# A change to a kernel

A Trainium2 kernel in Tile. Each change is traced through the code before it is run; then its result is given, and at the end why.

## The inputs

From the reference program:

~~~python
D_MODEL = 1024
BATCH = 1
SEQ = 256
DEPTH = 1
N_MEM = 256
EPS = 1e-6
GLA_HEADS = 4
GLA_DK = D_MODEL // 16
GLA_DV = D_MODEL // 8
GLA_RANK = 16
GLA_GATE_NORMALIZER = 16.0
GLA_CHUNK = 64
MOBA_HEADS = 4
MOBA_DH = D_MODEL // 16
MOBA_BLOCK = 256
MOBA_TOPK = 3
MOBA_QBLOCK = 128
MEM_HEADS = 4
MEM_DH = D_MODEL // 16
GLA_QK_W = GLA_HEADS * GLA_DK
GLA_V_W = GLA_HEADS * GLA_DV
MOBA_W = MOBA_HEADS * MOBA_DH
MEM_W = MEM_HEADS * MEM_DH
D_MIX = GLA_V_W + MOBA_W + MEM_W
IN_SPLITS = (GLA_QK_W, GLA_QK_W, GLA_V_W, GLA_V_W, GLA_RANK, MOBA_W, MOBA_W, MOBA_W, MEM_W)
D_IN = sum(IN_SPLITS)
N_GROUPS = 4
EXPERTS_PER_GROUP = 8
N_EXPERTS = N_GROUPS * EXPERTS_PER_GROUP
MOE_TOPK = 2
MOE_FF = D_MODEL // 2
MOE_BLOCK = 128
kernel_name = 'hymba_gla_moba_mem_hmoe_layer'
_drawn_inputs = setup_inputs
def setup_inputs(seed: int = 0) -> dict:
    key = jax.random.key(seed)
    ks = jax.random.split(key, 24)
    L = DEPTH
    def nrm(k, shape, fan_in):
        return jax.random.normal(k, shape, jnp.float32) * fan_in ** -0.5
    def gain(k, shape):
        return 1.0 + 0.02 * jax.random.normal(k, shape, jnp.float32)
    return {
        'x': jax.random.normal(ks[0], (BATCH, SEQ, D_MODEL), jnp.float32),
        'mem': jax.random.normal(ks[1], (BATCH, N_MEM, D_MODEL), jnp.float32),
        'attn_norm_g': gain(ks[2], (L, D_MODEL)),
        'mem_norm_g': gain(ks[3], (L, D_MODEL)),
        'w_in': nrm(ks[4], (L, D_MODEL, D_IN), D_MODEL),
        'w_gla_gk': nrm(ks[5], (L, GLA_RANK, GLA_QK_W), GLA_RANK),
        'b_gla_gk': 0.1 * jax.random.normal(ks[6], (L, GLA_QK_W), jnp.float32),
        'gla_out_norm_g': gain(ks[7], (L, GLA_DV)),
        'moba_q_norm_g': gain(ks[8], (L, MOBA_DH)),
        'moba_k_norm_g': gain(ks[9], (L, MOBA_DH)),
        'w_mem_kv': nrm(ks[10], (L, D_MODEL, 2 * MEM_W), D_MODEL),
        'mem_q_norm_g': gain(ks[11], (L, MEM_DH)),
        'mem_k_norm_g': gain(ks[12], (L, MEM_DH)),
        'w_out': nrm(ks[13], (L, D_MIX, D_MODEL), D_MIX),
        'ffn_norm_g': gain(ks[14], (L, D_MODEL)),
        'w_router_group': nrm(ks[15], (L, D_MODEL, N_GROUPS), D_MODEL),
        'b_router_group': 0.01 * jax.random.normal(ks[16], (L, N_GROUPS), jnp.float32),
        'w_router_expert': nrm(ks[17], (L, N_GROUPS, D_MODEL, EXPERTS_PER_GROUP), D_MODEL),
        'b_router_expert': 0.01 * jax.random.normal(ks[18], (L, N_GROUPS, EXPERTS_PER_GROUP), jnp.float32),
        'w_gate': nrm(ks[19], (L, N_EXPERTS, D_MODEL, MOE_FF), D_MODEL),
        'w_up': nrm(ks[20], (L, N_EXPERTS, D_MODEL, MOE_FF), D_MODEL),
        'w_down': nrm(ks[21], (L, N_EXPERTS, MOE_FF, D_MODEL), MOE_FF),
    }
def setup_inputs(seed=0):
    import zlib
    import numpy as np
    out = dict(_drawn_inputs(seed))
    spreads = {}
    factors = {'mem_norm_g': 8.0,
     'gla_out_norm_g': 25.131,
     'moba_q_norm_g': 29.929,
     'moba_k_norm_g': 29.432,
     'mem_q_norm_g': 8.0,
     'mem_k_norm_g': 8.0,
     'b_router_group': 62.178,
     'b_router_expert': 25.006,
     'b_gla_gk': 2.903,
     'ffn_norm_g': 8.0}
    for name, (base, spread) in spreads.items():
        noise = np.random.default_rng([zlib.crc32(name.encode()), seed]).standard_normal(out[name].shape)
        drawn = base * np.exp(spread * noise) if base else spread * noise
        out[name] = jnp.asarray(drawn.astype(out[name].dtype))
    for name, factor in factors.items():
        out[name] = (out[name] * factor).astype(out[name].dtype)
    return out
~~~

## The kernel

This version passes the check below. Parts that the changes do not touch are left out, as marked.

~~~python
from contextlib import ExitStack
import numpy as np
import concourse.bass as bass
import concourse.tile as tile
from concourse import mybir
from concourse.masks import make_identity
F32 = mybir.dt.float32
F32R = mybir.dt.float32r
BF16 = mybir.dt.bfloat16
I32 = mybir.dt.int32
U32 = mybir.dt.uint32
AF = mybir.ActivationFunctionType
# ... lines 13 to 15 left out
P = 128
T = 256
NT = T // P
D = 1024
KD = D // P
FF = 512
KF = FF // P
NE = 32
# ... lines 24 to 26 left out
NBLK = 16
EPS = 1e-6
BIG = 1e30
RING = 17
W4 = 4
LATE = 3
H4 = 4
SLOPES = [2.0 ** (-8.0 * (h + 1) / H4) for h in range(H4)]
def layer(tc, x, mem, attn_norm_g, mem_norm_g, w_in, w_gla_gk, b_gla_gk, gla_out_norm_g,
# ... lines 36 to 39 left out
    with ExitStack() as ctx:
        const = ctx.enter_context(tc.tile_pool(name="const", bufs=1))
        keep = ctx.enter_context(tc.tile_pool(name="keep", bufs=1))
        oh_pool = ctx.enter_context(tc.tile_pool(name="oh", bufs=2))
        ring = ctx.enter_context(tc.tile_pool(name="ring", bufs=RING))
        psum = ctx.enter_context(tc.tile_pool(name="psum", bufs=1, space=PSUM))
        fctx = ctx.enter_context(ExitStack())
        stage = fctx.enter_context(tc.tile_pool(name="stage", bufs=2))
        work = fctx.enter_context(tc.tile_pool(name="work", bufs=4))
        small = fctx.enter_context(tc.tile_pool(name="small", bufs=2))
        load = nc.sync.dma_start
        def bank(tag, name):
            return psum.tile([P, 512], F32, tag=tag, name=name, bufs=4 if tag == "mm" else 2)
        def slot(name, dtype=F32):
            return ring.tile([P, 2048], dtype, tag="chunk", name=name)
        def chunk(src, name, shape, v=None):
            v = slot(name) if v is None else v
            if len(shape) == 2:
                v = v.rearrange("p (a b) -> p a b", a=shape[0])
            else:
                v = v.rearrange("p (a b c) -> p a b c", a=shape[0], b=shape[1])
            load(out=v, in_=src)
            return v
        def load_rows(src, t, name):
# ... lines 64 to 73 stand in the diff
        nc.gpsimd.memset(mhalf, -0.5)
        hT = [slot(f"hT{n}", F32R).rearrange("p (a b) -> p a b", a=KD) for n in range(2)]
# ... lines 76 to 122 stand in the diff
        posm = keep.tile([P, NT, NE], F32, name="posm")
        gates = keep.tile([P, NT, NE], F32, name="gates")
        blk_pos = keep.tile([P, NT, NBLK], F32, name="blk_pos")
        blk_gate = keep.tile([P, NT, NBLK], F32, name="blk_gate")
        blk_e = keep.tile([P, NBLK], F32, name="blk_e")
        blk_n = keep.tile([P, 1], I32, name="blk_n")
        cur = keep.tile([P, 1], F32, name="cur")
        tot = keep.tile([P, NE], F32, name="tot")
        dec = keep.tile([P, 8], F32, name="dec")
        def batch_onehot(b):
            oh = oh_pool.tile([P, NT, EB, C], F32, name=f"oh{b}", tag="oh")
            nc.vector.tensor_tensor(oh, iota_s.unsqueeze(1).unsqueeze(1).to_broadcast([P, NT, EB, C]),
                                    posm[:, :, EB * b:EB * b + EB].unsqueeze(3).to_broadcast([P, NT, EB, C]),
                                    op=ALU.is_equal)
            return oh
        def rstd_of(ss, n, width, name):
            ms = small.tile([P, n], F32, name="ms_" + name, tag="ms")
            nc.vector.tensor_scalar(ms, ss, 1.0 / width, EPS, op0=ALU.mult, op1=ALU.add)
            r = small.tile([P, n], F32, name="rs_" + name, tag="rs")
            nc.gpsimd.tensor_tensor(r, ms, mhalf[:, 0:n], op=ALU.pow)
            return r
        def split(src, hi, lo):
            nc.scalar.copy(hi, src)
            nc.vector.tensor_tensor(lo, src, hi.bitcast(F32), op=ALU.subtract)
        PASSES = ((0, 0), (0, 1), (1, 0))
        def split_w(src, name):
            n = src.shape[1]
# ... lines 150 to 179 stand in the diff
            for _, k in pattern:
                n *= k
            ti = scr[:, 0:n]
            nc.gpsimd.iota(ti, pattern=pattern, base=base, channel_multiplier=cm)
            nc.gpsimd.tensor_copy(dst, ti)
            return dst
        iota_s = iota(const.tile([P, C], F32, name="iota_s"), [[1, C]], base=1)
        iota_b = iota(const.tile([P, P], F32, name="iota_b"), [[1, P]], base=1)
        iota_e = iota(const.tile([P, NE], F32, name="iota_e"), [[1, NE]])
        iota_g = iota(const.tile([P, NE], F32, name="iota_g"), [[1, 4], [0, 8]])
        amask = const.tile([P, P], I32, name="amask")
        nc.gpsimd.memset(amask, 1)
        nc.gpsimd.affine_select(out=amask, in_=amask, pattern=[[1, P]], base=0, channel_multiplier=-1,
                                compare_op=ALU.is_ge, fill=0)
        nc.gpsimd.memset(amask[0:64, 64:128], 0)
        ltri = const.tile([P, P], BF16, name="ltri")
        nc.gpsimd.memset(ltri, 1.0)
        nc.gpsimd.affine_select(out=ltri, in_=ltri, pattern=[[1, P]], base=-1, channel_multiplier=-1,
# ... lines 198 to 260 stand in the diff
            qn = work.tile([P, 512], F32, name="qn_" + name, tag="w2")[:, 0:64 * n]
            nc.scalar.activation(qn, ps, AF.Square)
            ss = small.tile([P, n], F32, name="ss_" + name, tag="ss")
            nc.vector.tensor_reduce(ss, qn.rearrange("p (a b) -> p a b", b=64), axis=AX.X, op=ALU.add)
            r = rstd_of(ss, n, 64, name)
            nc.vector.tensor_tensor(qn.rearrange("p (a b) -> p a b", b=64), ps.rearrange("p (a b) -> p a b", b=64),
                                    r.unsqueeze(2).to_broadcast([P, n, 64]), op=ALU.mult)
            return qn
        def heads_T(qns, n, g0, dst, name):
            for t, qn in enumerate(qns):
                pt = bank("tr", f"ptn_{name}{t}").rearrange("p (a b) -> p a b", a=4)
                for j in range(n // 2):
                    nc.tensor.transpose(pt[:, j], qn[:, P * j:P * j + P], ident)
                a = n // 4
                nc.vector.tensor_tensor(dst[:, :, P * t:P * t + P].rearrange("p (a b) c -> p a b c", a=a),
                                        pt[:, 0:n // 2].rearrange("p (a b) c -> p a b c", a=a),
                                        graw[:, g0:g0 + a].unsqueeze(2).unsqueeze(3).to_broadcast([P, a, 2, P]),
                                        op=ALU.mult)
# ... lines 279 to 330 stand in the diff
            pe = work.tile([P, 4, T], F32, name="pe_" + name, tag="w4", bufs=W4)
            if mask_t is not None:
                sm = pe
                rel = work.tile([P, T], F32, name=f"rel{t}", tag="w2")
                iota(rel, [[-1, T]], base=P * t, cm=1)
                nc.gpsimd.affine_select(out=rel, in_=rel, pattern=[[-1, T]], base=P * t, channel_multiplier=1,
                                        compare_op=ALU.is_ge, fill=BIG * 1e3)
                for h in range(H4):
                    nc.vector.scalar_tensor_tensor(sm[:, h, 0:n], rel[:, 0:n], -8.0 * SLOPES[h],
                                                   sc[h % 2][:, h // 2], op0=ALU.mult, op1=ALU.add)
                nc.vector.tensor_reduce(nm, sm[:, :, 0:n], axis=AX.X, op=ALU.max, negate=True)
                srcs = [sm[:, h, 0:n] for h in range(H4)]
            else:
                for par in range(2):
                    nc.vector.tensor_reduce(nm[:, par:4:2], sc[par], axis=AX.X, op=ALU.max, negate=True)
                srcs = [sc[h % 2][:, h // 2] for h in range(H4)]
            nc.vector.tensor_scalar(nm, nm, 0.125, None, op0=ALU.mult)
            for h in range(H4):
                nc.scalar.activation(pe[:, h, 0:n], srcs[h], AF.Exp, bias=nm[:, h:h + 1], scale=0.125,
                                     accum_out=den[:, h:h + 1])
            rd = small.tile([P, 4], F32, name="rd_" + name, tag="rd")
            nc.vector.reciprocal(rd, den)
            for h in range(H4):
                nc.vector.tensor_scalar(pe[:, h, 0:n], pe[:, h, 0:n], rd[:, h:h + 1], None, op0=ALU.mult)
            for jb in range(n // P):
                pt = bank("tr", f"ptp_{name}{jb}").rearrange("p (a b) -> p a b", a=4)
                for h in range(H4):
                    nc.tensor.transpose(pt[:, h], pe[:, h, P * jb:P * jb + P], ident)
                nc.scalar.copy(pT[:, jb, :, P * t:P * t + P], pt)
        def scores(qT, kT, t, n, name):
            ps = [bank("at", f"ps_{name}{par}").rearrange("p (a b) -> p a b", a=2)[:, :, 0:n] for par in range(2)]
            for pr in range(2):
                for par in range(2):
                    s = slice(64 * par, 64 * par + 64)
                    nc.tensor.matmul(ps[par][:, pr], qT[s, pr, P * t:P * t + P], kT[s, pr, 0:n], start=True, stop=True)
            return ps
        def pv(vals, pT, causal, k0, name):
            for pr in range(2):
                po = bank("at", f"po_{name}{pr}")[:, 0:T]
                for jb in range(NT):
                    j0 = P * jb if causal else 0
                    for par in range(2):
                        h = 2 * pr + par
                        d = slice(64 * par, 64 * par + 64)
                        nc.tensor.matmul(po[d, j0:T], vals[:, jb, 64 * h:64 * h + 64], pT[:, jb, h, j0:T],
                                         start=(jb == 0), stop=(jb == 1), skip_group_check=True)
                split(po, mix[1][:, 0, k0 + pr], mix[1][:, 1, k0 + pr])
        mbP = keep.tile([P, NT, H4, T], F32, name="mbP", tag="xn")
# ... lines 379 to 390 stand in the diff
            po = bank("mm", f"po_g{t}")
            for h in range(H4):
                nc.tensor.matmul(po[:, P * h:P * h + P], aT[h % 2][:, 2 * t + h // 2], vg[:, t, P * h:P * h + P],
                                 start=(h == 0), stop=False, skip_group_check=True)
            for pr in range(2):
                for cc in range(2):
                    c = 2 * t + cc
                    if c > 0:
                        nc.tensor.matmul(po[64 * cc:64 * cc + 64, 256 * pr:256 * pr + 256],
                                         qd[:, pr, 64 * c:64 * c + 64], st[c][:, pr], start=False, stop=True,
                                         skip_group_check=True)
            po_g.append(po)
        on = [sg1[:, 512 + 512 * t:1024 + 512 * t] for t in range(NT)]
        for t in range(NT):
            sq = work.tile([P, 512], F32, name=f"sq_g{t}", tag="w2")
            nc.scalar.activation(sq, po_g[t], AF.Square)
            ss = small.tile([P, 4], F32, name=f"ss_g{t}", tag="ss")
            nc.vector.tensor_reduce(ss, sq.rearrange("p (a b) -> p a b", b=P), axis=AX.X, op=ALU.add)
            r = rstd_of(ss, 4, P, f"g{t}")
# ... lines 410 to 416 stand in the diff
            softmax_T(scores(mqT, mkT, t, T, f"mm{t}"), T, None, mmP, t, f"mm{t}")
        for t, ps in enumerate(proj(w_r, hT, "p_r")):
            rs = work.tile([P, 512], F32, name=f"rs{t}", tag="w2")
            nc.scalar.activation(rs, ps, AF.Silu)
            nc.vector.tensor_tensor(on[t], on[t], rs, op=ALU.mult)
            pt = bank("tr", f"pt_g{t}").rearrange("p (a b) -> p a b", a=4)
            for h in range(H4):
                nc.tensor.transpose(pt[:, h], on[t][:, P * h:P * h + P], ident)
            tg = work.tile([P, 4, P], F32, name=f"tg_g{t}", tag="w2")
            nc.scalar.activation(tg, pt, AF.Copy, scale=gno)
# ... lines 427 to 433 stand in the diff
            wp = split_w(w_o[(k // 2 + 2) % 4][:, k % 2:k % 2 + 1], name)
            for t in ts:
                for half in range(2):
                    for n, (a, b) in enumerate(PASSES):
                        nc.tensor.matmul(po[t][half], mix[k // 4][:, a, k % 4, P * t:P * t + P],
                                         wp[b][:, 0, 512 * half:512 * half + 512],
# ... lines 440 to 456 stand in the diff
            xT = stage.tile([P, KD, P], F32, name=f"xT{t}", tag="hi")
# ... lines 458 to 470 stand in the diff
            return v.to_broadcast([P, NT, n])
        iota_e2, iota_g2 = (v.unsqueeze(1).to_broadcast([P, NT, NE]) for v in (iota_e, iota_g))
        gm = sm_tile([P, NT, 8], "gm")
        gi = sm_tile([P, NT, 8], "gi", U32)
        for t in range(NT):
            nc.vector.max(gm[:, t], lg[:, t, 0:8])
            nc.vector.max_index(gi[:, t], gm[:, t], lg[:, t, 0:8])
# ... lines 478 to 482 left out
        nc.vector.scalar_tensor_tensor(le, pen, -BIG, lg[:, :, 8:40], op0=ALU.mult, op1=ALU.add)
# ... lines 484 to 495 left out
        nc.vector.tensor_tensor(sel, s0, s1, op=ALU.add)
        pp = bank("at", "pp")
        nc.tensor.matmul(pp[:, 0:32], ltri, sel[:, 0], start=True, stop=True)
        nc.tensor.matmul(pp[:, 32:64], ones, sel[:, 0], start=True, stop=False)
        nc.tensor.matmul(pp[:, 32:64], ltri, sel[:, 1], start=False, stop=True)
        nc.vector.scalar_tensor_tensor(posm, pp[:, 0:64].rearrange("p (a b) -> p a b", a=NT), 1.0, sel,
# ... lines 502 to 508 stand in the diff
        den = sm_tile([P, NT], "dng")
        ex4 = sm_tile([P, NT, 4], "ex4")
        exl = sm_tile([P, NT, NE], "exl")
        for t in range(NT):
            nc.scalar.activation(ex4[:, t], lg[:, t, 0:4], AF.Exp, bias=ng[:, t, 0:1], accum_out=den[:, t:t + 1])
            nc.scalar.activation(exl[:, t], le[:, t], AF.Exp, bias=ng[:, t, 1:2])
        nc.vector.tensor_tensor(exl, exl, sel, op=ALU.mult)
        den2 = sm_tile([P, NT], "den2")
        nc.vector.tensor_reduce(den2, exl, axis=AX.X, op=ALU.add)
        nc.vector.tensor_tensor(den2, den2, den, op=ALU.mult)
        nc.vector.reciprocal(den, den2)
        nc.vector.tensor_tensor(gates, exl, wide(den.unsqueeze(2), NE), op=ALU.mult)
        pt = bank("at", "ptot")
        nc.tensor.matmul(pt[:, 0:32], ones, sel[:, 0], start=True, stop=False)
# ... lines 523 to 530 stand in the diff
        def gather(oh, name):
            xg = ex.tile([P, KD, P], F32, name="xg_" + name, tag="xg", bufs=1)
            pgs = [bank("tr", f"pg_{name}{q}").rearrange("p (a b) -> p a b", a=4) for q in range(2)]
            for t in range(NT):
                for q in range(2):
                    for j in range(4):
                        nc.tensor.matmul(pgs[q][:, j], xn[:, t, 4 * q + j], oh[:, t], start=(t == 0 and j == 0),
                                         stop=(t == NT - 1), skip_group_check=True)
            for q in range(2):
                nc.vector.tensor_tensor(xg[:, 4 * q:4 * q + 4], pgs[q],
                                        g_ffn[:, 4 * q:4 * q + 4].unsqueeze(2).to_broadcast([P, 4, P]), op=ALU.mult)
            return xg
        def swiglu_T(pg, pu, name):
            sg = ex.tile([P, FF], F32, name="sg_" + name, tag="sg", bufs=1)
            nc.scalar.activation(sg, pg, AF.Silu)
            nc.vector.tensor_tensor(sg, sg, pu, op=ALU.mult)
            ph = bank("tr", "ph_" + name).rearrange("p (a b) -> p a b", a=4)
# ... lines 548 to 552 left out
        def spread(ohg, name):
            ps = bank("tr", "pst_" + name)[:, 0:T]
# ... lines 555 to 559 left out
        def combine(sT, pdn, name, cols):
# ... lines 561 to 563 left out
            for t in range(NT):
                pc = bank("at", f"pc_{name}{t}{cols}")[:, 0:n]
# ... lines 566 to 576 left out
        tiles = {}
# ... lines 578 to 600 left out
        def batch(b, final=False):
# ... lines 602 to 631 left out
            else:
                prefetch(len(loads))
                for c in range(8):
# ... lines 635 to 643 left out
                    if c in (3, 5, 6, 7):
                        c0 = {3: 0, 5: 4}.get(c, c) * P
# ... lines 646 to 648 left out
        def overflow_blocks():
# ... lines 650 to 662 left out
            shp = [P, NBLK, NE]
# ... lines 664 to 688 left out
        def overflow():
            nblk = nc.values_load(blk_n[0:1, 0:1], min_val=0, max_val=NBLK)
            with tc.For_i(0, nblk, 1):
# ... lines 692 to 715 left out
                for i in range(KD):
                    for w, ps in ((w_gate, pg), (w_up, pu)):
                        wt = ex.tile([P, 1, FF], F32, name="ovw", tag="y", bufs=2)
                        src = w[0, bass.ds(e, 1)].rearrange("e (p i) f -> p e i f", i=KD)
# ... lines 720 to 723 left out
                for i in range(KF):
                    for half in range(2):
                        wt = ex.tile([P, 1, FF], F32, name="ovw", tag="y", bufs=2)
                        src = w_down[0, bass.ds(e, 1)].rearrange("e (i p) n -> p e i n", p=P)
# ... lines 728 to 742 left out
def kernel(**inputs):
# ... lines 744 to 747 left out
    for name in _INS:
        a = np.ascontiguousarray(inputs[name])
        arrays[f"in_{name}_dram"] = a
        args.append(nc.dram_tensor(f"in_{name}_dram", a.shape, mybir.dt.from_np(a.dtype), kind="ExternalInput").ap())
    args.append(nc.dram_tensor("out_0_dram", (1, T, D), F32, kind="ExternalOutput").ap())
# ... lines 753 to 756 left out
~~~

## The check

Each version is built for the chip and then run in the instruction-level simulator with its race detector on. The run must end, and the outputs must be finite and agree with the reference within bounds. A version can fail by a data race, a semaphore race, a deadlock, NaN or inf, wrong values, a read of memory that it has not written, or a refusal by the build. The simulator fills memory that was never written with NaN and refuses most reads of bytes that still belong to an earlier tile. Tile gives a tile its slot at its first write; tiles of one tag take their slots in the order in which the code first writes them, while other ready work may be reordered; a deadlock over slots is found when the kernel is built.

## Change 1, to the kernel above

~~~diff
--- before.py
+++ after.py
@@ -64,10 +64,6 @@
             r = work.tile([P, D], F32, name=name, tag="w4", bufs=W4)
             load(out=r, in_=src[0, P * t:P * t + P])
             return r
-        def load_p8(src, name):
-            t = const.tile([P, KD], F32, name=name)
-            load(out=t, in_=src[0].rearrange("(p i) -> p i", i=KD))
-            return t
         ident = const.tile([P, P], F32, name="ident")
         make_identity(nc, ident)
         mhalf = const.tile([P, 8], F32, name="mhalf")
@@ -76,47 +72,57 @@
         memT = [slot(f"memT{n}", F32R).rearrange("p (a b) -> p a b", a=KD) for n in range(2)]
         sg0, sg1, sh0, sh1 = slot("sg0"), slot("sg1"), slot("sh0"), slot("sh1")
         mix = [slot(f"mix{n}", F32R).rearrange("p (a b c) -> p a b c", a=2, b=4) for n in range(2)]
-        nc.vector.memset(sg0, 0.0)
-        nc.vector.memset(sg1, 0.0)
-        for s in (sh0, sh1):
+        for s in (sg0, sg1, sh0, sh1):
             nc.gpsimd.memset(s[:, 0:1], 0.0)
         for s in [m[:, 0, 0, 0:2] for m in mix] + [m[:, 0, 0:2] for m in hT + memT]:
             nc.gpsimd.memset(s.bitcast(F32), 0.0)
-        win = w_in[0].rearrange("(p i) e -> p i e", i=KD)
+        win = w_in[0].rearrange("(i p) e -> p i e", p=P)
+        def win_half(src, c0, name, h):
+            return chunk(src[:, 4 * h:4 * h + 4, c0:c0 + 512], f"{name}{h}", (4, 512))
         def win_chunk(src, c0, name):
-            return [chunk(src[:, 4 * h:4 * h + 4, c0:c0 + 512], f"{name}{h}", (4, 512)) for h in range(2)]
+            return [win_half(src, c0, name, h) for h in range(2)]
+        def load_gain(g, name):
+            t = work.tile([P, D], F32, name=name, tag="w4", bufs=W4)
+            load(out=t, in_=g[0:1, :].broadcast_to([P, D]))
+            return t
         x2 = keep.tile([P, NT, D], F32, name="x2")
-        for t in range(NT):
-            load(out=x2[:, t], in_=x[0, P * t:P * t + P])
-        g_attn = load_p8(attn_norm_g, "g_attn")
+        load(out=x2[:, 0], in_=x[0, 0:P])
+        g_attn = load_gain(attn_norm_g, "g_attn")
+        load(out=x2[:, 1], in_=x[0, P:T])
+        w_mb = win_chunk(win, 1552, "w_mb")
         wlr = const.tile([P, KD, 16], F32, name="wlr")
         load(out=wlr, in_=win[:, :, 1536:1552])
-        w_qk = win_chunk(win, 0, "w_qk")
+        w_qk = [win_half(win, 0, "w_qk", 0)]
+        mems = [load_rows(mem, 0, "mem0")]
+        w_qk.append(win_half(win, 0, "w_qk", 1))
         wgk = work.tile([16, 256], F32, name="wgk", tag="w2")
         load(out=wgk, in_=w_gla_gk[0])
         bgk = const.tile([P, 2], F32, name="bgk")
         load(out=bgk, in_=b_gla_gk[0].rearrange("(n p) -> p n", p=P))
+        mems.append(load_rows(mem, 1, "mem1"))
+        g_mem = load_gain(mem_norm_g, "g_mem")
         graw = const.tile([P, 4], F32, name="graw")
         for c, g in enumerate((moba_q_norm_g, moba_k_norm_g, mem_q_norm_g, mem_k_norm_g)):
             for half in range(2):
-                load(out=graw[64 * half:64 * half + 64, c:c + 1], in_=g[0].rearrange("(p o) -> p o", o=1))
-        w_mb = win_chunk(win, 1552, "w_mb")
-        g_mem = load_p8(mem_norm_g, "g_mem")
+                nc.gpsimd.dma_start(out=graw[64 * half:64 * half + 64, c:c + 1], in_=g[0].rearrange("(p o) -> p o", o=1))
         w_v = win_chunk(win, 512, "w_v")
-        g_ffn = load_p8(ffn_norm_g, "g_ffn")
         gno = const.tile([P, 1], F32, name="gno")
         load(out=gno, in_=gla_out_norm_g[0].rearrange("(p o) -> p o", o=1))
+        g_ffn = const.tile([P, KD], F32, name="g_ffn")
+        load(out=g_ffn, in_=ffn_norm_g[0].rearrange("(p i) -> p i", i=KD))
+        w_kv = win_chunk(w_mem_kv[0].rearrange("(i p) e -> p i e", p=P), 0, "w_kv")
         wr = const.tile([P, KD, 40], F32, name="wr")
         nc.gpsimd.memset(wr[:, :, 4:8], 0.0)
-        load(out=wr[:, :, 0:4], in_=w_router_group[0].rearrange("(p i) g -> p i g", i=KD))
+        load(out=wr[:, :, 0:4], in_=w_router_group[0].rearrange("(i p) g -> p i g", p=P))
         for g in range(4):
-            load(out=wr[:, :, 8 + 8 * g:16 + 8 * g], in_=w_router_expert[0, g].rearrange("(p i) e -> p i e", i=KD))
+            load(out=wr[:, :, 8 + 8 * g:16 + 8 * g], in_=w_router_expert[0, g].rearrange("(i p) e -> p i e", p=P))
         br = const.tile([P, 40], F32, name="br")
         nc.gpsimd.memset(br[:, 4:8], -BIG)
         load(out=br[:, 0:4], in_=b_router_group[0:1, :].broadcast_to([P, 4]))
         load(out=br[:, 8:40], in_=b_router_expert.rearrange("l g e -> l (g e)").broadcast_to([P, 32]))
+        gfn = const.tile([P, KD], F32, name="gfn")
+        load(out=gfn, in_=ffn_norm_g[0].rearrange("(i p) -> p i", p=P))
         w_e = win_chunk(win, 2064, "w_e")
-        w_kv = win_chunk(w_mem_kv[0].rearrange("(p i) e -> p i e", i=KD), 0, "w_kv")
         w_r = win_chunk(win, 1024, "w_r")
         w_o = [chunk(w_out[0, 256 * c:256 * c + 256].rearrange("(k p) n -> p k n", p=P), f"w_o{c}", (2, D))
                for c in (2, 3, 0, 1)]
@@ -150,30 +156,26 @@
             parts = [stage.tile([P, n, 1024 // n], F32R, name=f"{name}_{k}", tag=k) for k in ("hi", "lo")]
             split(src, *parts)
             return parts
-        def norm(src, name):
+        def norm(src, g, name):
             junk = work.tile([P, D], BF16, name="junk_" + name, tag="w2")
             ss = small.tile([P, 1], F32, name="ss_" + name, tag="ss")
             nc.scalar.activation(junk, src, AF.Square, accum_out=ss)
             r = rstd_of(ss, 1, D, name)
-            xh = work.tile([P, KD, P], F32, name="xh_" + name, tag="w4", bufs=W4)
-            nc.vector.tensor_scalar(xh, src.rearrange("p (q i) -> p i q", i=KD), r, None, op0=ALU.mult)
+            xh = work.tile([P, D], F32, name="xh_" + name, tag="w4", bufs=W4)
+            nc.vector.scalar_tensor_tensor(xh, src, r, g, op0=ALU.mult, op1=ALU.mult)
             return xh
-        def norm_T(xh, t, g, dst, name):
+        def norm_T(xh, t, dst, name):
             for q in range(2):
                 pt = bank("tr", f"pt_{name}{q}").rearrange("p (a b) -> p a b", a=4)
                 for j in range(4):
-                    nc.tensor.transpose(pt[:, j], xh[:, 4 * q + j], ident)
-                tg = work.tile([P, 4, P], F32, name=f"tg_{name}{q}", tag="w2")
-                nc.vector.tensor_tensor(tg, pt, g[:, 4 * q:4 * q + 4].unsqueeze(2).to_broadcast([P, 4, P]), op=ALU.mult)
-                split(tg, *(d[:, 4 * q:4 * q + 4, P * t:P * t + P] for d in dst))
+                    nc.tensor.transpose(pt[:, j], xh[:, 512 * q + P * j:512 * q + P * j + P], ident)
+                split(pt, *(d[:, 4 * q:4 * q + 4, P * t:P * t + P] for d in dst))
+        xhs = [norm(x2[:, t], g_attn, f"x{t}") for t in range(NT)]
+        for t in range(NT):
+            norm_T(xhs[t], t, hT, f"x{t}")
         cmask = const.tile([P, 8, 64], BF16, name="cmask")
-        nc.vector.memset(cmask, 1.0)
-        nc.vector.memset(cmask[:, :, 0:1], 0.0)
-        wl = work.tile([P, KD, P], F32, name="wl", tag="w4", bufs=W4)
-        nc.vector.memset(wl, 0.0)
-        xhs = [norm(x2[:, t], f"x{t}") for t in range(NT)]
-        for t in range(NT):
-            norm_T(xhs[t], t, g_attn, hT, f"x{t}")
+        nc.gpsimd.memset(cmask, 1.0)
+        nc.gpsimd.memset(cmask[:, :, 0:1], 0.0)
         scr = const.tile([P, T], I32, name="scr")
         def iota(dst, pattern, base=0, cm=0):
             n = 1
@@ -198,63 +200,15 @@
                                 compare_op=ALU.is_ge, fill=0.0)
         ones = const.tile([P, P], BF16, name="ones")
         nc.gpsimd.memset(ones, 1.0)
-        pqk = [bank("mm", f"pqk{n}").rearrange("p (a b) -> p a b", a=2) for n in range(2)]
-        for pc in range(4):
-            wp = split_w(w_qk[pc // 2][:, 2 * (pc % 2):2 * (pc % 2) + 2], f"wqk{pc}")
-            for ii in range(2):
-                i = 2 * pc + ii
-                for m in range(4):
-                    for n, (a, b) in enumerate(PASSES):
-                        nc.tensor.matmul(pqk[m // 2][:, m % 2], wp[b][:, ii, P * m:P * m + P], hT[a][:, i],
-                                         start=(i == 0 and n == 0 and m % 2 == 0), stop=(i == KD - 1 and n == 2),
-                                         skip_group_check=True)
-        nc.vector.tensor_copy(wl[:, :, 0:16], wlr)
-        wl2 = split_w(wl, "wl")
-        plr = bank("at", "plr")[:, 0:T]
-        for i in range(KD):
-            for n, (a, b) in enumerate(PASSES):
-                nc.tensor.matmul(plr, wl2[b][:, i], hT[a][:, i], start=(i == 0 and n == 0),
-                                 stop=(i == KD - 1 and n == 2))
-        lrT = work.tile([16, T], F32, name="lrT", tag="w2")
-        nc.scalar.copy(lrT, plr[0:16])
-        pz = bank("at", "pz").rearrange("p (a b) -> p a b", a=2)
-        for pr in range(2):
-            nc.tensor.matmul(pz[:, pr], wgk[:, P * pr:P * pr + P], lrT, start=True, stop=True)
-        pq, pk = pqk
-        shp = sh0.rearrange("p (n a b) -> p n a b", n=4, a=2)
-        zabs, gl = shp[:, 0], shp[:, 1]
-        for pr in range(2):
-            nc.scalar.activation(zabs[:, pr], pz[:, pr], AF.Abs, bias=bgk[:, pr:pr + 1])
-            nc.vector.tensor_scalar(gl[:, pr], pz[:, pr], bgk[:, pr:pr + 1], 0.0, op0=ALU.add, op1=ALU.min)
-        nc.scalar.activation(zabs, zabs, AF.Exp, scale=-1.0)
-        nc.scalar.activation(zabs, zabs, AF.Ln, bias=1.0)
-        nc.vector.tensor_tensor(gl, gl, zabs, op=ALU.subtract)
-        cumf, leftf = shp[:, 2], shp[:, 3]
-        cum = cumf.rearrange("p a (c b) -> p (a c) b", b=64)
-        left = leftf.rearrange("p a (c b) -> p (a c) b", b=64)
-        nc.vector.tensor_tensor_scan(cumf.rearrange("p a b -> p (a b)"), cmask.rearrange("p a b -> p (a b)"),
-                                     gl.rearrange("p a b -> p (a b)"), 0.0, op0=ALU.mult, op1=ALU.add)
-        e1 = work.tile([P, 2, T], F32, name="e1", tag="w2")
-        nc.scalar.activation(e1, cumf, AF.Exp, scale=1.0 / 16)
-        nc.vector.tensor_copy(dec, e1.rearrange("p a (c b) -> p (a c) b", b=64)[:, :, 63])
-        e2, e3 = zabs, gl
-        nc.scalar.activation(e2, cumf, AF.Exp, scale=-1.0 / 16)
-        nc.vector.tensor_tensor(left, cum[:, :, 63:64].to_broadcast([P, 8, 64]), cum, op=ALU.subtract)
-        nc.scalar.activation(e3, leftf, AF.Exp, scale=1.0 / 16)
-        qd, ki, ke = [
-            sg0[:, 512 * n:512 * n + 512].rearrange("p (a b) -> p a b", a=2) for n in range(3)]
-        nc.vector.scalar_tensor_tensor(qd, pq, 0.125, e1, op0=ALU.mult, op1=ALU.mult)
-        nc.vector.tensor_tensor(ki, pk, e2, op=ALU.mult)
-        nc.vector.tensor_tensor(ke, pk, e3, op=ALU.mult)
         def proj(wc, src, name):
             ps = [bank("mm", f"{name}{t}") for t in range(NT)]
-            for pc in range(4):
-                wp = split_w(wc[pc // 2][:, 2 * (pc % 2):2 * (pc % 2) + 2], f"{name}w{pc}")
-                for ii in range(2):
-                    i = 2 * pc + ii
-                    for t in range(NT):
+            for h in range(2):
+                wps = [split_w(wc[h][:, 2 * c:2 * c + 2], f"{name}w{h}{c}") for c in range(2)]
+                for t in range(NT):
+                    for ii in range(4):
+                        i = 4 * h + ii
                         for n, (a, b) in enumerate(PASSES):
-                            nc.tensor.matmul(ps[t], src[a][:, i, P * t:P * t + P], wp[b][:, ii],
+                            nc.tensor.matmul(ps[t], src[a][:, i, P * t:P * t + P], wps[ii // 2][b][:, ii % 2],
                                              start=(i == 0 and n == 0), stop=(i == KD - 1 and n == 2))
             return ps
         def head_norm(ps, n, name):
@@ -279,52 +233,68 @@
         mbT = sh1[:, 0:1024].rearrange("p (a b) -> p a b", a=4)
         vg = sh1[:, 1024:2048].rearrange("p (a b) -> p a b", a=NT)
         mbn = [head_norm(ps, 8, f"mb{t}") for t, ps in enumerate(proj(w_mb, hT, "p_mb"))]
-        for t in range(NT):
-            norm_T(norm(load_rows(mem, t, f"mem{t}"), f"m{t}"), t, g_mem, memT, f"m{t}")
-        for t, ps in enumerate(proj(w_v, hT, "p_v")):
-            nc.scalar.copy(vg[:, t], ps)
+        wl = [const.tile([P, KD, 16], F32R, name=f"wl{n}") for n in range(2)]
+        split(wlr, *wl)
+        plr = bank("at", "plr")[:, 0:32].rearrange("p (a b) -> p a b", a=NT)
+        for t in range(NT):
+            for i in range(KD):
+                for n, (a, b) in enumerate(PASSES):
+                    nc.tensor.matmul(plr[:, t], hT[a][:, i, P * t:P * t + P], wl[b][:, i],
+                                     start=(t == 0 and i == 0 and n == 0), stop=(i == KD - 1 and n == 2),
+                                     skip_group_check=True)
+        lr = small.tile([P, NT, 16], F32, name="lr", bufs=1)
+        nc.scalar.copy(lr, plr)
+        ptl = bank("tr", "pt_lr")[0:16, 0:T]
+        for t in range(NT):
+            nc.tensor.transpose(ptl[:, P * t:P * t + P], lr[:, t], ident)
+        lrT = work.tile([16, T], F32, name="lrT", tag="w2")
+        nc.scalar.copy(lrT, ptl)
+        pz = bank("at", "pz").rearrange("p (a b) -> p a b", a=2)
+        for pr in range(2):
+            nc.tensor.matmul(pz[:, pr], wgk[:, P * pr:P * pr + P], lrT, start=True, stop=True)
+        shp = sh0.rearrange("p (n a b) -> p n a b", n=4, a=2)
+        zabs, gl = shp[:, 0], shp[:, 1]
+        for pr in range(2):
+            nc.scalar.activation(zabs[:, pr], pz[:, pr], AF.Abs, bias=bgk[:, pr:pr + 1])
+            nc.vector.tensor_scalar(gl[:, pr], pz[:, pr], bgk[:, pr:pr + 1], 0.0, op0=ALU.add, op1=ALU.min)
+        nc.scalar.activation(zabs, zabs, AF.Exp, scale=-1.0)
+        nc.scalar.activation(zabs, zabs, AF.Ln, bias=1.0)
+        nc.vector.tensor_tensor(gl, gl, zabs, op=ALU.subtract)
+        cumf, leftf = shp[:, 2], shp[:, 3]
+        cum = cumf.rearrange("p a (c b) -> p (a c) b", b=64)
+        left = leftf.rearrange("p a (c b) -> p (a c) b", b=64)
+        nc.vector.tensor_tensor_scan(cumf.rearrange("p a b -> p (a b)"), cmask.rearrange("p a b -> p (a b)"),
+                                     gl.rearrange("p a b -> p (a b)"), 0.0, op0=ALU.mult, op1=ALU.add)
+        e1 = work.tile([P, 2, T], F32, name="e1", tag="w2")
+        nc.scalar.activation(e1, cumf, AF.Exp, scale=1.0 / 16)
+        nc.vector.tensor_copy(dec, e1.rearrange("p a (c b) -> p (a c) b", b=64)[:, :, 63])
+        e2, e3 = zabs, gl
+        nc.scalar.activation(e2, cumf, AF.Exp, scale=-1.0 / 16)
+        nc.vector.tensor_tensor(left, cum[:, :, 63:64].to_broadcast([P, 8, 64]), cum, op=ALU.subtract)
+        nc.scalar.activation(e3, leftf, AF.Exp, scale=1.0 / 16)
+        pqk = [bank("mm", f"pqk{n}").rearrange("p (a b) -> p a b", a=2) for n in range(2)]
+        for pc in range(4):
+            wp = split_w(w_qk[pc // 2][:, 2 * (pc % 2):2 * (pc % 2) + 2], f"wqk{pc}")
+            for ii in range(2):
+                i = 2 * pc + ii
+                for m in range(4):
+                    for n, (a, b) in enumerate(PASSES):
+                        nc.tensor.matmul(pqk[m // 2][:, m % 2], wp[b][:, ii, P * m:P * m + P], hT[a][:, i],
+                                         start=(i == 0 and n == 0 and m % 2 == 0), stop=(i == KD - 1 and n == 2),
+                                         skip_group_check=True)
+        pq, pk = pqk
+        qd, ki, ke = [
+            sg0[:, 512 * n:512 * n + 512].rearrange("p (a b) -> p a b", a=2) for n in range(3)]
+        nc.vector.scalar_tensor_tensor(qd, pq, 0.125, e1, op0=ALU.mult, op1=ALU.mult)
+        nc.vector.tensor_tensor(ki, pk, e2, op=ALU.mult)
+        nc.vector.tensor_tensor(ke, pk, e3, op=ALU.mult)
+        zero = nc.gpsimd.memset
+        zero(sg0[:, 1536:2048], 0.0)
+        for c in range(4):
+            zero(sg1[:, 512 * c:512 * c + 512], 0.0)
+        for t in range(NT):
+            norm_T(norm(mems[t], g_mem, f"m{t}"), t, memT, f"m{t}")
         heads_T(mbn, 8, 0, mbT, "mb")
-        ken = left.rearrange("p a b -> p (a b)").rearrange("p (a b c) -> p a b c", a=NT, b=2)
-        pt = bank("tr", "pt_ke").rearrange("p (a b) -> p a b", a=4)
-        for t in range(NT):
-            for pr in range(2):
-                nc.tensor.transpose(pt[:, 2 * t + pr], ke[:, pr, P * t:P * t + P], ident)
-        nc.scalar.copy(ken.rearrange("p a b c -> p (a b) c"), pt)
-        aT = [s.rearrange("p (a b) -> p a b", a=4) for s in (sg0[:, 1536:2048], sg1[:, 0:512])]
-        pa = [bank("at", f"pa{par}").rearrange("p (a b) -> p a b", a=4) for par in range(2)]
-        for t in range(NT):
-            for pr in range(2):
-                for par in range(2):
-                    s = slice(64 * par, 64 * par + 64)
-                    nc.tensor.matmul(pa[par][:, 2 * t + pr], ki[s, pr, P * t:P * t + P], qd[s, pr, P * t:P * t + P],
-                                     start=True, stop=True)
-        for par in range(2):
-            nc.vector.copy_predicated(aT[par], amask.unsqueeze(1).to_broadcast([P, 4, P]), pa[par])
-        st = [None] + [sg1[:, 512 * c:512 * c + 512].rearrange("p (a b) -> p a b", a=2) for c in (1, 2, 3)]
-        pd = [bank("mm", f"pd{c}").rearrange("p (a b) -> p a b", a=2) for c in range(3)]
-        for cs in ((0, 1), (2,)):
-            for pr in range(2):
-                for c in cs:
-                    s = slice(64 * (c % 2), 64 * (c % 2) + 64)
-                    nc.tensor.matmul(pd[c][:, pr], ken[s, c // 2, pr], vg[s, c // 2, 256 * pr:256 * pr + 256],
-                                     start=True, stop=True)
-        for c in range(3):
-            for pr in range(2):
-                for par in range(2):
-                    d = slice(64 * par, 64 * par + 64)
-                    f = slice(P * par, P * par + P)
-                    if c == 0:
-                        nc.vector.tensor_copy(st[1][d, pr, f], pd[c][d, pr, f])
-                    else:
-                        nc.vector.scalar_tensor_tensor(
-                            st[c + 1][d, pr, f], st[c][d, pr, f], dec[d, 4 * pr + c:4 * pr + c + 1],
-                            pd[c][d, pr, f], op0=ALU.mult, op1=ALU.add)
-        vb = zabs.rearrange("p a b -> p (a b)").rearrange("p (a b) -> p a b", a=NT)
-        mqT = gl
-        mqn = []
-        for t, ps in enumerate(proj(w_e, hT, "p_e")):
-            nc.scalar.copy(vb[:, t], ps[:, 0:256])
-            mqn.append(head_norm(ps[:, 256:512], 4, f"mq{t}"))
         def softmax_T(sc, n, mask_t, pT, t, name):
             nm = small.tile([P, 4], F32, name="nm_" + name, tag="nm")
             den = small.tile([P, 4], F32, name="den_" + name, tag="den")
@@ -379,12 +349,56 @@
         for t in range(NT):
             n = P * (t + 1)
             softmax_T(scores(mbT[:, 0:2], mbT[:, 2:4], t, n, f"mb{t}"), n, t, mbP, t, f"mb{t}")
+        for t, ps in enumerate(proj(w_v, hT, "p_v")):
+            nc.scalar.copy(vg[:, t], ps)
+        ken = left.rearrange("p a b -> p (a b)").rearrange("p (a b c) -> p a b c", a=NT, b=2)
+        pt = bank("tr", "pt_ke").rearrange("p (a b) -> p a b", a=4)
+        for t in range(NT):
+            for pr in range(2):
+                nc.tensor.transpose(pt[:, 2 * t + pr], ke[:, pr, P * t:P * t + P], ident)
+        nc.scalar.copy(ken.rearrange("p a b c -> p (a b) c"), pt)
+        aT = [s.rearrange("p (a b) -> p a b", a=4) for s in (sg0[:, 1536:2048], sg1[:, 0:512])]
+        pa = [bank("at", f"pa{par}").rearrange("p (a b) -> p a b", a=4) for par in range(2)]
+        for t in range(NT):
+            for pr in range(2):
+                for par in range(2):
+                    s = slice(64 * par, 64 * par + 64)
+                    nc.tensor.matmul(pa[par][:, 2 * t + pr], ki[s, pr, P * t:P * t + P], qd[s, pr, P * t:P * t + P],
+                                     start=True, stop=True)
+        for par in range(2):
+            nc.vector.copy_predicated(aT[par], amask.unsqueeze(1).to_broadcast([P, 4, P]), pa[par])
+        st = [None] + [sg1[:, 512 * c:512 * c + 512].rearrange("p (a b) -> p a b", a=2) for c in (1, 2, 3)]
+        pd = [bank("mm", f"pd{c}").rearrange("p (a b) -> p a b", a=2) for c in range(3)]
+        for cs in ((0, 1), (2,)):
+            for pr in range(2):
+                for c in cs:
+                    s = slice(64 * (c % 2), 64 * (c % 2) + 64)
+                    nc.tensor.matmul(pd[c][:, pr], ken[s, c // 2, pr], vg[s, c // 2, 256 * pr:256 * pr + 256],
+                                     start=True, stop=True)
+        for c in range(3):
+            for pr in range(2):
+                for par in range(2):
+                    d = slice(64 * par, 64 * par + 64)
+                    f = slice(P * par, P * par + P)
+                    if c == 0:
+                        nc.vector.tensor_copy(st[1][d, pr, f], pd[c][d, pr, f])
+                    else:
+                        nc.vector.scalar_tensor_tensor(
+                            st[c + 1][d, pr, f], st[c][d, pr, f], dec[d, 4 * pr + c:4 * pr + c + 1],
+                            pd[c][d, pr, f], op0=ALU.mult, op1=ALU.add)
         mkT = cumf
         mv = ken.rearrange("p a b c -> p a (b c)")
         mkn = []
         for t, ps in enumerate(proj(w_kv, memT, "p_kv")):
             nc.scalar.copy(mv[:, t], ps[:, 256:512])
             mkn.append(head_norm(ps[:, 0:256], 4, f"mk{t}"))
+        heads_T(mkn, 4, 3, mkT, "mk")
+        vb = zabs.rearrange("p a b -> p (a b)").rearrange("p (a b) -> p a b", a=NT)
+        mqT = gl
+        mqn = []
+        for t, ps in enumerate(proj(w_e, hT, "p_e")):
+            nc.scalar.copy(vb[:, t], ps[:, 0:256])
+            mqn.append(head_norm(ps[:, 256:512], 4, f"mq{t}"))
         heads_T(mqn, 4, 2, mqT, "mq")
         po_g = []
         for t in range(NT):
@@ -410,7 +424,6 @@
             nc.vector.tensor_tensor(on[t].rearrange("p (a b) -> p a b", b=P),
                                     po_g[t].rearrange("p (a b) -> p a b", b=P),
                                     r.unsqueeze(2).to_broadcast([P, 4, P]), op=ALU.mult)
-        heads_T(mkn, 4, 3, mkT, "mk")
         pv(vb, mbP, True, 0, "mb")
         mmP = keep.tile([P, NT, H4, T], F32, name="mmP", tag="xn")
         for t in range(NT):
@@ -427,7 +440,7 @@
             split(tg, *(mix[0][:, n, :, P * t:P * t + P] for n in range(2)))
         pv(mv, mmP, False, 2, "mm")
         xn = keep.tile([P, NT, KD, P], F32, name="xn", tag="xn")
-        nc.vector.tensor_tensor(wr, wr, g_ffn.unsqueeze(2).to_broadcast([P, KD, 40]), op=ALU.mult)
+        nc.vector.tensor_tensor(wr, wr, gfn.unsqueeze(2).to_broadcast([P, KD, 40]), op=ALU.mult)
         lg = small.tile([P, NT, 40], F32, name="lg", bufs=1)
         po = [[bank("mm", f"p_o{t}{half}") for half in range(2)] for t in range(NT)]
         def out_proj(k, ts, name):
@@ -440,17 +453,14 @@
                                          start=(k == 4 and n == 0), stop=(k == 3 and n == 2))
         for k in (4, 5, 6, 7, 0, 1, 2, 3):
             out_proj(k, range(NT), f"wo{k}")
-        xps, rss = [], []
-        for t in range(NT):
-            xp = work.tile([P, KD, P], F32, name=f"xp{t}", tag="w4", bufs=W4)
+        rss = []
+        for t in range(NT):
             ssh = small.tile([P, 2], F32, name=f"ssh{t}", tag="ssh")
             for half in range(2):
-                c = slice(512 * half, 512 * half + 512)
-                dst = xp[:, :, 64 * half:64 * half + 64]
-                nc.vector.tensor_tensor(dst, po[t][half].rearrange("p (q i) -> p i q", i=KD),
-                                        x2[:, t, c].rearrange("p (q i) -> p i q", i=KD), op=ALU.add)
-                junk = work.tile([P, KD, 64], F32, name=f"junk2_{t}{half}", tag="w2")
-                nc.scalar.activation(junk, dst, AF.Square, accum_out=ssh[:, half:half + 1])
+                xs = x2[:, t, 512 * half:512 * half + 512]
+                nc.vector.tensor_tensor(xs, xs, po[t][half], op=ALU.add)
+                junk = work.tile([P, 512], F32, name=f"junk2_{t}{half}", tag="w2")
+                nc.scalar.activation(junk, xs, AF.Square, accum_out=ssh[:, half:half + 1])
             ss = small.tile([P, 1], F32, name=f"ss2_{t}", tag="ss")
             nc.vector.tensor_tensor(ss, ssh[:, 0:1], ssh[:, 1:2], op=ALU.add)
             rss.append(rstd_of(ss, 1, D, f"f{t}"))
@@ -458,13 +468,12 @@
             for q in range(2):
                 pt = bank("tr", f"pt_f{t}{q}").rearrange("p (a b) -> p a b", a=4)
                 for j in range(4):
-                    nc.tensor.transpose(pt[:, j], xp[:, 4 * q + j], ident)
+                    nc.tensor.transpose(pt[:, j], x2[:, t, 512 * q + P * j:512 * q + P * j + P], ident)
                 (nc.vector.tensor_copy, nc.scalar.copy)[q](xT[:, 4 * q:4 * q + 4], pt)
             pl = bank("at", f"pl{t}")[:, 0:40]
             for i in range(KD):
                 nc.tensor.matmul(pl, xT[:, i], wr[:, i], start=(i == 0), stop=(i == KD - 1))
             nc.vector.scalar_tensor_tensor(lg[:, t], pl, rss[t], br, op0=ALU.mult, op1=ALU.add)
-            xps.append(xp)
         def sm_tile(shape, name, dtype=F32):
             return small.tile(shape, dtype, name=name, bufs=1)
         def wide(v, n):
@@ -502,7 +511,7 @@
                                        op0=ALU.add, op1=ALU.mult)
         oh0 = batch_onehot(0)
         for t in range(NT):
-            nc.scalar.activation(xn[:, t], xps[t], AF.Copy, scale=rss[t])
+            nc.scalar.activation(xn[:, t], x2[:, t].rearrange("p (q i) -> p i q", i=KD), AF.Copy, scale=rss[t])
         ng = sm_tile([P, NT, 2], "ng")
         nc.vector.tensor_scalar(ng[:, :, 0:1], gm[:, :, 0:1], -1.0, None, op0=ALU.mult)
         nc.vector.tensor_scalar(ng[:, :, 1:2], em[:, :, 0:1], -1.0, None, op0=ALU.mult)
@@ -523,8 +532,6 @@
         nc.tensor.matmul(pt[:, 0:32], ones, sel[:, 1], start=False, stop=True)
         nc.vector.tensor_copy(tot, pt[:, 0:32])
         nc.vector.memset(cur, 0.0)
-        for t in range(NT):
-            nc.gpsimd.tensor_copy(x2[:, t].rearrange("p (q i) -> p i q", i=KD), xps[t])
         fctx.close()
         late = ctx.enter_context(tc.tile_pool(name="late", bufs=LATE))
         ex = ctx.enter_context(tc.tile_pool(name="ex", bufs=2))
~~~

### Trace

1. Hunks in order.
- `load_p8` is removed.
- The full memsets of `sg0`, `sg1` become one-column memsets. `win`, `w_kv`, `wr` change to layout "(i p)". `g_attn`, `g_mem` become [128,1024] tiles of tag "w4". `mem0`, `mem1` load early (tag "w4"). Loads on the sync queue are reordered, `graw` moves to the gpsimd queue, `gfn` is new.
- `norm` applies the gain, `norm_T` splits straight from PSUM, and `wl` (w4) is removed.
- The qk and low-rank block moves. `proj` makes two `split_w` pairs live at once (stage tags "hi", "lo").
- `wl` is two const F32R tiles. `plr` is [128,2,16], `lr` and `ptl` are new, and the late zeroing of `sg0`/`sg1` runs on gpsimd.
- The v, `ken`, `aT`, `st` blocks move after the mb softmax. `heads_T(mkn)` moves before `p_e`.
- `wr` is scaled by `gfn`. The residual is added in place in `x2`, `xp` is removed, `xn` reads `x2` through a rearrange, and the final copy is removed.

2. Tag "w4", `W4 = 4`. Can every first write get a slot? First writes in code order: `g_attn` (1), `mem0` (2), `mem1` (3), `g_mem` (4), `xh_x0` (5), `xh_x1` (6), `xh_m0`, `xh_m1`, then the `pe` tiles. The first four are DMA loads that come before `xhs = [norm(x2[:, t], g_attn, ...)]` in the code. Tiles of one tag are first written in code order, so these four hold all four slots before `xh_x0` is written.

3. What would free a slot for `xh_x0`?
- `g_attn` is read by `scalar_tensor_tensor(xh, src, r, g, ...)`, which is the instruction that first writes `xh_x0`, and again by the one that writes `xh_x1`. It is released only after both run, and both need a slot first.
- `mem0` is read by the Square in `norm(mems[0], g_mem, "m0")`, which could run, and by the `scalar_tensor_tensor` that writes `xh_m0`. That tile is w4 as well and is ordered after `xh_x0` and `xh_x1`.
- `mem1` is held the same way by `xh_m1`.
- `g_mem` is read only by the writers of `xh_m0` and `xh_m1`.

Each of the four holders is released only by an instruction that needs a fifth w4 slot. No ordering of other ready work breaks this. In the passing version the sequence was `wl`, `xh_x0`, `xh_x1`, `mem0`: `xh_x0` was freed by transposes that need no w4 slot, so `xh_m0` could follow. The new version has a closed cycle over slots, and such a cycle is found when the kernel is built.

4. Is the pool larger than four for this tag? `load_gain`, `load_rows` and `norm` all pass `tag="w4", bufs=W4`, the diff leaves `W4 = 4` untouched, and the pool default `bufs=4` agrees. Even with five slots, `xh_x0` would take the fifth and `xh_x1` would wait only for the transposes of `xh_x0`; with four, nothing moves. The finding of step 3 stands.

5. Ring, `RING = 17`. Eight slots go to `hT`, `memT`, `sg0`, `sg1`, `sh0`, `sh1`, with two more for `mix`, ten in all, each still claimed by a small memset. Seven remain: `w_mb0`, `w_mb1`, `w_qk0`, `w_qk1`, `w_v0`, `w_v1`, `w_kv0`. `w_kv1` waits for `w_mb0`, freed by `proj(w_mb, ...)`, the first projection in the new order. Consumption runs mb, qk, v, kv, e, r, matching the load order. No second cycle here apart from the dependence on `hT`, which step 3 blocks.

6. Stage tags, `bufs=2`. In `proj`, h = 0 takes both "hi" and both "lo" slots for c = 0, 1. The twelve matmuls per t read `wps[ii // 2][b][:, ii % 2]`, with i = 0..3. For h = 1 the splits wait for those matmuls, which write `ps[0]`, `ps[1]` of tag "mm" (four banks). Two live tiles fit two slots. `start` is at i = 0, n = 0 per bank, and each t has its own bank.

7. `plr` flags. Both t share one bank, at columns 0:16 and 16:32, and `start` is set only at t = 0, i = 0, n = 0. The Trainium skill, "PSUM — Partial Sum Buffer", states that a first matmul clears the written bits of the whole bank over the quadrants it writes, and that a later matmul overwrites where the bit is clear. The output spans 128 partitions, so t = 1 overwrites columns 16:32 at i = 0, n = 0 and adds afterwards. The columns are disjoint, as that idiom requires. Whether the builder takes an F32R moving operand 16 columns wide: the Trainium skill does not say.

8. Layouts. `norm_T` transposes `xh[:, 512*q + P*j : ...]`, so `hT[p, i]` holds feature 128·i + p, matching `win` "(i p)" and `w_kv` "(i p)". The gain is applied along the free axis before the transpose. `xT` has the same layout as `wr` and `gfn`. `xn[:, t]` reads `x2` as "p (q i) -> p i q", giving feature 8·q + i, which matches `g_ffn` "(p i)" in `gather`. `x2` holds x plus the projection after `tensor_tensor(xs, xs, po[t][half])`, so the removed copy is replaced.

9. Zeroing. `zero(sg0[:, 1536:2048])` and the four `sg1` pieces come before `copy_predicated(aT[par], ...)` and the `st` writes in code order, so the masked-out parts of `aT` and the off-diagonal blocks of `st` are zero. `sg0[:, 0:1536]` is fully written as `qd`, `ki`, `ke` before any read.

10. Aliases in `sh0`. `mkT = cumf` is written after `e1`, `e2`, `left` have read `cumf`. `mv` overwrites `ken` after the `pd` matmuls. `vb` and `mqT` overwrite `e2`, `e3` after `ki`, `ke` are formed. Each write follows its last reader in code order within one tile, where Tile tracks the dependency.

11. Space. Added: `wl` 2 × 512 B, `gfn` 32 B, `lr` 128 B; two small const tiles are removed. The w4 slot size stays 4096 B. The full total cannot be formed from the printed lines, and the growth is about 1 KiB.

12. Weighing. The w4 cycle of steps 2 to 4 is certain on every schedule: `g_attn`, `mem0`, `mem1`, `g_mem` fill four slots and `xh_x0` can never be written. It shows at build time during scheduling, before any simulation. A builder refusal of a new operand (step 7) or a space overflow (step 11) could come earlier but rests on nothing in the printed lines. The forecast is a deadlock over slots.

Verdict before the run: it deadlocks (chance of passing: 3 in 100).

### Result

The version deadlocked.

~~~text
DeadlockException: Deadlock detected!
Tile p_mbw10_hi_295 (needed by I-297, InstTensorCopy from kernel.py::151) is waiting for a slot of tag 'hi' of pool 'stage' (bufs=2); all of that tag's slots are held by p_mbw00_hi_263, p_mbw01_hi_267.
Tile xh_x0_197 (needed by I-198, InstTensorScalarPtr from kernel.py::165) is waiting for a slot of tag 'w4' of pool 'work' (bufs=4); all of that tag's slots are held by g_attn_108, g_mem_129, mem0_119, mem1_127.
Tile w_e0_165 (needed by I-166, InstDMACopy from kernel.py::61) is waiting for a slot of tag 'chunk' of pool 'ring' (bufs=17); all of that tag's slots are held by hT0_86, hT1_87, memT0_88, memT1_89, mix0_94, mix1_95, sg0_90, sg1_91, sh0_92, sh1_93, w_kv0_148, w_kv1_150, w_mb1_113, w_qk0_117, w_qk1_121, w_v0_140, w_v1_142.
If the tiles on a line above must be live at the same time, raise bufs= for their tag or give some of them another tag.
  line 760, in kernel: with tile.TileContext(nc) as tc:
~~~

## Trying a fix

Step 3 found it: `xh_x0_197` finds tag 'w4' (bufs=4) full of `g_attn_108`, `mem0_119`, `mem1_127`, `g_mem_129`; the 'hi' and 'chunk' lines only follow. Loading `mem1` and `g_mem` after `xhs` leaves both `xh` slots, without the 8192 bytes per partition that W4 = 6 costs.

~~~diff
--- before.py
+++ after.py
@@ -100,6 +100,4 @@
         bgk = const.tile([P, 2], F32, name="bgk")
         load(out=bgk, in_=b_gla_gk[0].rearrange("(n p) -> p n", p=P))
-        mems.append(load_rows(mem, 1, "mem1"))
-        g_mem = load_gain(mem_norm_g, "g_mem")
         graw = const.tile([P, 4], F32, name="graw")
         for c, g in enumerate((moba_q_norm_g, moba_k_norm_g, mem_q_norm_g, mem_k_norm_g)):
@@ -172,4 +170,6 @@
                 split(pt, *(d[:, 4 * q:4 * q + 4, P * t:P * t + P] for d in dst))
         xhs = [norm(x2[:, t], g_attn, f"x{t}") for t in range(NT)]
+        mems.append(load_rows(mem, 1, "mem1"))
+        g_mem = load_gain(mem_norm_g, "g_mem")
         for t in range(NT):
             norm_T(xhs[t], t, hT, f"x{t}")
~~~

`g_attn`, `mem0`, `xh_x0`, `xh_x1` fill the four slots. `g_attn` ends with the second norm, and the transposes free both `xh` tiles, which makes room for `mem1`, `g_mem` and `xh_m0`; writing `xh_m0` frees `mem0` for `xh_m1`. The patch adds no bytes. The deadlock may still have hidden a wrong value or a refused F32R operand; neither looks likely. Chance of passing: 85 in 100.

The patched version passed the check.

The run confirms the closed slot cycle and its cure; it also shows that the build takes the 16-column F32R operand and that the growth fits. No run was made on a chip. The patch cures the fault for the check with no bytes added. It gives up part of the early loading: `mem1` and `g_mem` now wait for w4 slots, while `mem0` stays early. Whether moving `g_mem` alone would do is untested.

## Why change 1 failed

The deciding rule is the check's: tiles of one tag are first written in code order, so early loads claim a shared tag's slots before the compute tiles whose writers must release them. Before the change the gains were const tiles from `load_p8`, outside that tag, and `load_rows(mem, ...)` came after the `xh_x` tiles. The patched version restores that order for `mem1` and keeps the full-width gains.

On a chip. The build stops while the instructions are being ordered, so no program exists and nothing reaches a chip.

The trace in hindsight. Steps 2 and 3 decided it. One aside in step 3 is false: the Square of `norm(mems[0], g_mem, "m0")` could not run, because it first writes `junk_m0` of tag "w2", which comes in code order after `qn_mb0`, and that needs the blocked `p_mb` matmuls. The finding does not rest on it.

In step 5, the release of `w_mb0` does not need `hT`: the `split_w` copies in `proj` free it, and the message shows `w_kv1_150` holding a slot, `w_mb0` gone and `w_e0_165` waiting. The dependence on `hT` begins with `w_mb1`, whose splits need "hi" slots.

Step 4's five-slot remark is not run. The patched version leaves the operand of step 7 and the tiles of step 11 as they were, so its pass settles both doubts for the check: the builder takes the 16-column F32R moving operand, and the space suffices.

To carry over. When loads are hoisted early into a tag that later compute tiles share, list the tag's first writes in code order up to `bufs`, and check that at least one holder is released by instructions that need no further slot of that tag, neither themselves nor through what they wait for. Repeat this for each later first write.
